# A change to a kernel

A Trainium2 kernel in raw Bass for eight cores. Each change is traced through the code before it is run; then its result is given, and at the end why.

## The inputs

From the reference program:

~~~python
D_MODEL = 1024
BATCH = 1
SEQ = 1024
DEPTH = 1
HEAD_DIM = 64
N_HEADS_A = 8
N_HEADS_B = 8
N_KV_B = 2
GQA_GROUP = N_HEADS_B // N_KV_B
D_A = N_HEADS_A * HEAD_DIM
D_B = N_HEADS_B * HEAD_DIM
D_KV_B = N_KV_B * HEAD_DIM
D_MIX = D_A + D_B
SPLITS = (D_A, 2 * D_A, 3 * D_A, 4 * D_A, 4 * D_A + D_B, 4 * D_A + D_B + D_KV_B, 4 * D_A + D_B + 2 * D_KV_B)
D_IN = 4 * D_A + 2 * D_B + 2 * D_KV_B
DIL_PATTERNS = ((128, 1), (512, 4), (2048, 16))
BLOCK = 128
GRID_W = 64
ROPE_THETA = 10000.0
N_BUCKETS = 32
MAX_DISTANCE = 1024
PLE_DIM = 256
EPS = 1e-6
NEG_INF = -1e30
kernel_name = "hybrid_dilated_gqa2drope_encoder_layer"
_drawn_inputs = setup_inputs
def setup_inputs(seed: int = 0) -> dict:
    key = jax.random.key(seed)
    ks = jax.random.split(key, 13)
    f32 = jnp.float32
    x = jax.random.normal(ks[0], (BATCH, SEQ, D_MODEL), f32)
    p = jax.random.normal(ks[1], (DEPTH, BATCH, SEQ, PLE_DIM), f32)
    ln_g = 1.0 + 0.02 * jax.random.normal(ks[2], (DEPTH, D_MODEL), f32)
    w_in = jax.random.normal(ks[3], (DEPTH, D_MODEL, D_IN), f32) * D_MODEL ** -0.5
    qn_a = 1.0 + 0.02 * jax.random.normal(ks[4], (DEPTH, HEAD_DIM), f32)
    kn_a = 1.0 + 0.02 * jax.random.normal(ks[5], (DEPTH, HEAD_DIM), f32)
    qn_b = 1.0 + 0.02 * jax.random.normal(ks[6], (DEPTH, HEAD_DIM), f32)
    kn_b = 1.0 + 0.02 * jax.random.normal(ks[7], (DEPTH, HEAD_DIM), f32)
    w_out = jax.random.normal(ks[8], (DEPTH, D_MIX, D_MODEL), f32) * D_MIX ** -0.5
    w_ple = jax.random.normal(ks[9], (DEPTH, PLE_DIM, D_MODEL), f32) * PLE_DIM ** -0.5
    w_pgate = jax.random.normal(ks[10], (DEPTH, D_MODEL, D_MODEL), f32) * D_MODEL ** -0.5
    rel_bias = 0.5 * jax.random.normal(ks[11], (N_BUCKETS, N_HEADS_A), f32)
    return {"x": x, "p": p, "ln_g": ln_g, "w_in": w_in, "qn_a": qn_a, "kn_a": kn_a,
            "qn_b": qn_b, "kn_b": kn_b, "w_out": w_out, "w_ple": w_ple,
            "w_pgate": w_pgate, "rel_bias": rel_bias}
def setup_inputs(seed=0):
    import zlib
    import numpy as np
    out = dict(_drawn_inputs(seed))
    spreads = {}
    factors = {'ln_g': 8.0,
     'qn_a': 8.0,
     'kn_a': 8.0,
     'qn_b': 8.0,
     'kn_b': 8.0,
     'rel_bias': 2.916,
     'p': 3.567,
     'w_ple': 3.582,
     'w_pgate': 5.101}
    for name, (base, spread) in spreads.items():
        noise = np.random.default_rng([zlib.crc32(name.encode()), seed]).standard_normal(out[name].shape)
        drawn = base * np.exp(spread * noise) if base else spread * noise
        out[name] = __import__('jax').numpy.asarray(drawn.astype(out[name].dtype))
    for name, factor in factors.items():
        out[name] = (out[name] * factor).astype(out[name].dtype)
    return out
~~~

## The kernel

This version passes the check below. Parts that the changes do not touch are left out, as marked.

~~~python
import math
from contextlib import ExitStack
import concourse.bass as bass
import numpy as np
from concourse import mybir
F32 = mybir.dt.float32
F32R = mybir.dt.float32r
ACT = mybir.ActivationFunctionType
ALU = mybir.AluOpType
AX = mybir.AxisListType
CORES = 8
P = 128
SEQ = 1024
D_MODEL = 1024
KT = D_MODEL // P
MT = SEQ // P
HD = 64
NA = NB = 8
NKV = 2
N_BUCKETS, MAX_DISTANCE = 32, 1024
DIL_PATTERNS = ((128, 1), (512, 4), (2048, 16))
RES = 4
NEAR = 64
HALF = SEQ // 2
OWN = HALF // RES
WIN = (HALF + NEAR) // RES
KEYS_A = 2 * OWN + (RES - 1) * WIN
TILES_A = -(-KEYS_A // P)
LAST_A = KEYS_A - (TILES_A - 1) * P
PLE_DIM = 256
GRID_W = 64
EPS = 1e-6
MASKED = 1e30
LAST_M = TILES_A - 1
TILE_ORDER = (LAST_M,) + tuple(range(LAST_M))
assert OWN == P and KEYS_A == 688 and TILES_A == 6 and LAST_A <= HD
STRIP_RUNS = ((RES - 1, WIN), (2, OWN))
STRIP_USED = sum(n * (keys + P - 1) for n, keys in STRIP_RUNS)
STRIP = STRIP_USED + STRIP_USED % 2
QA, KA, VA, GA, QB, KVB, GB = 0, 512, 1024, 1536, 2048, 2560, 2816
RING = 9
WARM_UP, WARM_COLS = 3, 416
STAGES = 6
BIASES = 5
UNITS = NB + NA
OUT_ORDER = [(c, k) for ks in ((4, 5, 6, 7), (0, 1), (2, 3)) for c in range(2) for k in ks]
SLICES = []
# ... lines 48 to 55 left out
S_OUT = len(SLICES)
SLICES += [("out", k, 512 * c, 512, int(k == 3)) for c, k in OUT_ORDER]
S_PLE = len(SLICES)
SLICES += [("ple", k, 512 * c, 512, int(k == 1)) for c in range(2) for k in range(2)]
S_GATE = len(SLICES)
SLICES += [("pgate", k, 512 * c, 512, int(k == KT - 1)) for c in range(2) for k in range(KT)]
NS = len(SLICES)
RING_OUT = RING + 3
S_RAW = S_OUT + RING_OUT
RAW_HT, RAW_KB, RAW_VB = 2, 4, 4
RAW_EARLY = RAW_HT + RAW_KB
RAW = RAW_HT + STAGES + RAW_KB + RAW_VB
ACC1, ACC2, ACC3 = 0, 8, 14
ACC_OUT = 20
EARLY = RING - 3
PREFETCH = {u: EARLY + i for i, u in enumerate((0, 1, 2, 4, 5, 6))}
assert len(PREFETCH) == RING_OUT - EARLY
LATE = 29
LO_DVE = {0} | {s for s in range(S_RAW, NS) if (s - S_OUT) % 2 == 1}
def hi_count(s):
    return sum(q - S_OUT not in PREFETCH.values() for q in range(s + 1))
def lo_count(s):
    return sum((q in LO_DVE) == (s in LO_DVE) for q in range(s + 1))
def hybrid_layer(nc, xT, x_own, pT, ln_g, w_in, qn_a, kn_a, qn_b, kn_b, w_out, w_ple, w_pgate, rel_bias,
                 ident_c, onehot_c, mask_c, cos_c, sin_c, out):
    ctx = ExitStack()
    with ctx:
        def alloc(stack, name, shape, dt=F32):
            return stack.enter_context(nc.sbuf_tensor(name, shape, dt))
        def sem(name):
            return ctx.enter_context(nc.semaphore(name))
        strip_t = nc.dram_tensor("strip_scratch", (NA, STRIP), F32, kind="Internal")
        ident = alloc(ctx, "ident", [P, P])
        ring = alloc(ctx, "w_ring", [P, RING, 2, 512], F32R)
        stage = alloc(ctx, "w_stage", [P, STAGES, 512])
        QAH = alloc(ctx, "QA_high", [P, 2, NA // 2, P], F32R)
        QAL = alloc(ctx, "QA_low", [P, NA // 2, P], F32R)
        QBH = alloc(ctx, "QB_high", [P, NKV, NB // 2, P], F32R)
        gates = alloc(ctx, "gates", [P, D_MODEL])
        small = alloc(ctx, "small", [P, 256])
        gains = alloc(ctx, "gains", [P, 5, HD])
        relb_r = alloc(ctx, "relb_split", [2 * N_BUCKETS, NA], F32R)
        with ExitStack() as st:
            KTA = alloc(st, "KTA", [P, 2, NA // 2, KEYS_A], F32R)
        with ExitStack() as st:
            xnT = alloc(st, "xnT", [P, 2, KT, P], F32R)
            xnew = alloc(st, "xnew", [P, D_MODEL])
# ... lines 103 to 105 left out
        with ExitStack() as st:
            KTB = alloc(st, "KTB", [P, NKV, SEQ], F32R)
# ... lines 108 to 112 left out
        with ExitStack() as st:
            VB = alloc(st, "VB", [P, MT, NKV, 2 * HD], F32R)
# ... lines 115 to 128 left out
        with ExitStack() as st:
            VAT = alloc(st, "VA", [P, TILES_A, NA, 2 * HD], F32R)
        alloc(ctx, "place4", [P, TILES_A * NA * 2 * HD])
        with ExitStack() as st:
            sq = alloc(st, "sq", [P, 2, 512])
            rope_tmp = alloc(st, "rope_tmp", [P, 2, 512])
        with ExitStack() as st:
            probs = alloc(st, "probs", [P, max(2 * SEQ, 3 * KEYS_A)])
        with ExitStack() as st:
            alloc(st, "probs_0", [P, SEQ])
            va_end = alloc(st, "VA_last", [HD, 512])
        alloc(ctx, "place5", [P, max(2 * SEQ, 3 * KEYS_A)])
        with ExitStack() as st:
            tab_k = alloc(st, "tab_k", [P, 4, MT, HD // 2])
        with ExitStack() as st:
            xo = alloc(st, "x_own", [P, D_MODEL])
        alloc(ctx, "place6", [P, D_MODEL])
        tab_q = alloc(ctx, "tab_q", [P, 4, HD // 2])
        with ExitStack() as st:
            cs = alloc(st, "cos_sin", [P, 2, MT, HD // 2])
        with ExitStack() as st:
            QBL = alloc(st, "QB_low", [P, NB // 2, P], F32R)
        alloc(ctx, "place7", [P, 2 * MT * HD // 2])
        with ExitStack() as st:
            hT = alloc(st, "hT", [P, KT, 2 * SEQ + HD], F32R)
        with ExitStack() as st:
            yT = alloc(st, "yT", [P, 2, KT, P], F32R)
            PT = alloc(st, "PT", [P, 2, MT, 2, P], F32R)
            U = alloc(st, "U", [P, BIASES, KEYS_A])
# ... lines 158 to 176 left out
        ps = ctx.enter_context(nc.psum_tensor("ps", [P, 8, 512], F32))
# ... lines 178 to 192 left out
        ones_set = sem("ones_set")
# ... lines 194 to 196 left out
        item_sq, item_red, item_root, item_norm = sem("item_sq"), sem("item_red"), sem("item_root"), sem("item_norm")
        kb_sum, kb_root = sem("kb_sum"), sem("kb_root")
        item_t, item_hi, item_lo = sem("item_t"), sem("item_hi"), sem("item_lo")
        kb_raw, vb_hi, vb_lo, gate_done = sem("kb_raw"), sem("vb_hi"), sem("vb_lo"), sem("gate_done")
        va_end_out, va_end_sum = sem("va_end_out"), sem("va_end_sum")
        va_hi, va_lo = sem("va_hi"), sem("va_lo")
        s_ready, max_done, exp_done = sem("s_ready"), sem("max_done"), sem("exp_done")
        t_ready, pt_hi, pv_done = sem("t_ready"), sem("pt_hi"), sem("pv_done")
        pt_lo = sem("pt_lo")
        ot_out, ot_done, y_ready = sem("ot_out"), sem("ot_done"), sem("y_ready")
        den_inv, gate_div, y_read, y_done = sem("den_inv"), sem("gate_div"), sem("y_read"), sem("y_done")
        yt_ready, yt_hi, yt_lo = sem("yt_ready"), sem("yt_hi"), sem("yt_lo")
        own_in, p_in, p_split = sem("own_in"), sem("p_in"), sem("p_split")
# ... lines 210 to 213 left out
        def x_part(part, k, c0, c1):
            return hT[:, k, part * (SEQ + HD) + c0:part * (SEQ + HD) + c1]
        def ring_slot(s):
            n = s - S_OUT
            if n < 0:
                return ring[:, s % RING]
            slot = n % RING_OUT
            return ring[:, (S_OUT + slot) % RING] if slot < RING else ring_ht[:, slot - RING]
        def stage_slot(s):
            if s < S_RAW:
                return s % STAGES, s // STAGES
            m = (s - S_RAW) % RAW
            if RAW_EARLY <= m < RAW_EARLY + STAGES:
                at = (S_RAW + m - RAW_EARLY) % STAGES
                return at, len([q for q in range(S_RAW) if q % STAGES == at]) + (s - S_RAW) // RAW
            return STAGES + (m if m < RAW_EARLY else m - STAGES), (s - S_RAW) // RAW
        def staged(s):
            w, at = SLICES[s][3], stage_slot(s)[0]
            for place, n in ((stage, STAGES), (raw_ht, RAW_HT), (raw_kb, RAW_KB), (raw_vb, RAW_VB)):
                if at < n:
                    return place[:, at, 0:w]
                at -= n
        def wait_used(eng, s):
            if SLICES[s][4]:
                eng.wait_ge(acc_ready, sum(q[4] for q in SLICES[:s + 1]))
            else:
                eng.wait_ge(w_used, sum(not q[4] for q in SLICES[:s + 1]))
        def wait_split(eng, s):
            eng.wait_ge(w_lo_dve if s in LO_DVE else w_lo_pool, lo_count(s))
        def slot_free(eng, s):
            n = s - S_OUT
            if s < RING:
                return
            if n < RING:
                wait_used(eng, s - RING)
            elif n < RING_OUT:
                eng.wait_ge(acc_ready, ACC_OUT)
            else:
                wait_used(eng, s - RING_OUT)
        def stage_free(eng, s):
# ... lines 254 to 259 left out
            elif m < RAW_EARLY:
                eng.wait_ge(s_ready, NB)
            elif m < RAW_EARLY + STAGES:
                wait_split(eng, S_RAW + m - RAW_EARLY - STAGES)
            elif m < RAW:
                eng.wait_ge(pv_done, NB)
            else:
                wait_split(eng, s - RAW)
        def stage_in(eng, s):
            at, before = stage_slot(s)
            eng.wait_ge(w_in_s[at], 16 * (before + 1))
        N_ITEMS = 10
        STAT_BANKS = ps[:, 6:8, :].rearrange("p b (m d) -> p (b m) d", d=P)
        def strip_bank(b):
            return ps[0:NA, 7 - b % 2, :]
        def item_bank(i):
            return ps[:, 7 - i % 2, :]
        def item_rows(i):
            return slice(0, HD if i == LAST_M else P)
        def stat_of(m):
            return slice(MT, MT + 1) if m == LAST_M else slice(m, m + 1)
        def item_at(step):
            if 2 <= step < 10:
                return step - 2
            return {12: 8, 13: 9}.get(step)
        ROWS = [slice(0, HD), slice(HD, P)]
        def item_highs(i):
            bank = item_bank(i)
            if i < TILES_A:
                n = P if i != TILES_A - 1 else LAST_A
                return [(bank[ROWS[g], :].rearrange("p (j n) -> p j n", n=P)[:, :, 0:n],
                         KTA[ROWS[g], g, :, i * P:i * P + n]) for g in range(2)]
            if i < 8:
                high = QAH if i == 6 else QBH
                return [(bank[ROWS[g], :].rearrange("p (j n) -> p j n", n=P), high[ROWS[r], g])
                        for g in range(2) for r in (g, 1 - g)]
            return [(bank[ROWS[g], :], KTB[ROWS[g], g, 512 * (i - 8):512 * (i - 8) + 512]) for g in range(NKV)]
        def item_lows(i):
            if i < TILES_A:
                return [(src, high, KTA[ROWS[1 - g], g, :, i * P:i * P + src.shape[2]])
                        for g, (src, high) in enumerate(item_highs(i))]
            if i < 8:
                low = QAL if i == 6 else QBL
                return [(src, high, low[ROWS[g]]) for g, (src, high) in enumerate(item_highs(i)[::2])]
            return [(src, high, KTB[ROWS[1 - g], g, 512 * (i - 8):512 * (i - 8) + 512])
                    for g, (src, high) in enumerate(item_highs(i))]
        def unit(u):
            if u < NB:
                return False, u, u // 4, u % 4
            h = u - NB
            return True, h, h % 2, h // 2
        def keys_of(u):
            return KEYS_A if u >= NB else SEQ
        def tiles_of(u):
            return TILES_A if u >= NB else MT
        def rows_of(u, kt):
            return LAST_A if u >= NB and kt == TILES_A - 1 else P
        def probs_of(u):
            if u < NB:
                return probs[:, u % 2 * SEQ:u % 2 * SEQ + SEQ]
            at = (u - NB) % 3 * KEYS_A
            return probs[:, at:at + KEYS_A]
        def probs_before(u):
            return u - 2 if u < NB + 2 else u - 3
        def s_banks(u):
            b = 6 if u % 2 == 0 else 0
            return ps[:, b:b + 2, :].rearrange("p b n -> p (b n)")
        def t_tiles(u, b):
            return range(4 * b, min(4 * b + 4, tiles_of(u)))
        def pt_place(u, b, part):
            n = len(t_tiles(u, b))
            return (ps[:, 2 + b, 0:n * P].rearrange("p (t q) -> p t q", q=P), PT[:, u % 2, 4 * b:4 * b + n, part, :])
        OT_BANK = ps[:, 4, 0:2 * P]
        Y_BANK = ps[:, 5, :].rearrange("p (i d) -> p i d", d=2 * HD)
        def y_cols(g):
            c0 = D_MODEL // 2 + 256 * g if g < 2 else 256 * (g - 2)
            return slice(c0, c0 + 256)
        YT_PARTS = (((4, 5, 6, 7), 2), ((0, 1), 3), ((2, 3), 4))
        YT_BANKS = (6, 6, 1)
        OUT_BANKS = (7, 0)
        def yt_place(n, part):
            blocks = YT_PARTS[n][0]
            bank = ps[:, YT_BANKS[n], :].rearrange("p (j n) -> p j n", n=P)
            return bank[:, blocks[0] % 4:blocks[0] % 4 + len(blocks)], yT[:, part, blocks[0]:blocks[-1] + 1, :]
        PARTS = ((0, 0, 512, 6), (1, 0, 256, 7), (1, 256, 512, 0))
        def gate_bank(n):
            _, c0, c1, bank = PARTS[n]
            return ps[:, bank, 0:c1 - c0]
        def out_cols(n):
            c, c0, c1, _ = PARTS[n]
            return slice(512 * c + c0, 512 * c + c1)
        block = ctx.enter_context(nc.Block())
        @block.sync
        def _(sp):
            def load_slice(s):
                w, k, c0, n, _ = SLICES[s]
                stage_free(sp, s)
                sp.dma_start(staged(s), weights[w][0, k * P:(k + 1) * P, c0:c0 + n])\
                    .then_inc(w_in_s[stage_slot(s)[0]], 16)
# ... lines 359 to 372 left out
            for s in range(3 * KT, S_OUT + RING):
                load_slice(s)
                if s == 5 * KT + 4:
                    sp.wait_ge(strip_add, 3)
                    sp.dma_start(strip_t.ap(), strip_s[:, :]).then_inc(strip_out, 16)
            sp.wait_ge(item_norm, N_ITEMS)
            sp.dma_start(xo[:, :], x_own).then_inc(own_in, 16)
            def load_bias(h):
                if h >= BIASES:
                    sp.wait_ge(max_done, NB + h - BIASES + 1)
                at = f0 = 0
                for n, keys in STRIP_RUNS:
                    sp.dma_start(U[:, h % BIASES, f0:f0 + n * keys].rearrange("p (n k) -> p n k", k=keys),
                                 bass.AP(strip_t, h * STRIP + at, [[1, P], [keys + P - 1, n], [1, keys]]))\
                        .then_inc(u_in[h % BIASES], 16)
                    at += n * (keys + P - 1)
                    f0 += n * keys
# ... lines 390 to 407 left out
        def _(gp):
            n = [0]
            def link(ins):
                n[0] += 1
                ins.then_inc(pool, 1)
                gp.wait_ge(pool, n[0])
            gp.memset(msx, 1.0)
            gp.memset(ones, 1.0).then_inc(ones_set, 1)
            def lo_slice(s):
                if s in LO_DVE:
                    return
                w = SLICES[s][3]
                gp.wait_ge(w_hi, hi_count(s))
                slot = ring_slot(s)
                gp.tensor_tensor(slot[:, 1, 0:w], staged(s), slot[:, 0, 0:w].bitcast(F32),
                                 ALU.subtract).then_inc(w_lo_pool, 1)
            def split_slice(s):
                stage_in(gp, s)
                slot_free(gp, s)
                slot = ring_slot(s)
                link(gp.tensor_copy(slot[:, 0], staged(s)))
                gp.tensor_tensor(slot[:, 1], staged(s), slot[:, 0].bitcast(F32), ALU.subtract).then_inc(w_lo_pool, 1)
            def ot_add(u):
                gp.wait_ge(ot_out, u + 1)
                if u >= 2:
                    gp.wait_ge(y_ready, u - 1)
                gp.tensor_tensor(OTs[:, u % 2, :], OTc[:, u % 2, 0:P], OTc[:, u % 2, P:], ALU.add)\
                    .then_inc(ot_done, 1)
            def divide_gate(g):
                gt = gates[:, y_cols(g)].rearrange("p (i d) -> p i d", d=HD)
                gp.wait_ge(den_inv, g + 1)
                gp.wait_ge(gate_done, 2)
                gp.tensor_tensor(gt, gt, rden[:, 4 * g:4 * g + 4].unsqueeze(2).broadcast_to([P, 4, HD]), ALU.mult)\
                    .then_inc(gate_div, 1)
            def gate_heads(g):
                gp.wait_ge(y_read, g + 1)
                gp.wait_ge(gate_div, g + 1)
                gp.tensor_tensor(ynat[:, y_cols(g)], ysum[:, g % 2, :], gates[:, y_cols(g)], ALU.mult)\
                    .then_inc(y_done, 1)
            def split_p():
                gp.wait_ge(p_in, 16)
                link(gp.tensor_copy(pTr[:, 0], pTs[:, :, :]))
                gp.tensor_tensor(pTr[:, 1], pTs[:, :, :], pTr[:, 0].bitcast(F32), ALU.subtract).then_inc(p_split, 1)
            for s in range(S_OUT + EARLY):
                if s == 3 * KT:
                    gp.wait_ge(bias_in, 48)
                    gp.tensor_copy(onehot[:, :], onehot_in[:, :]).then_inc(onehot_set, 1)
                lo_slice(s)
            for u in range(UNITS):
                if u >= 2:
                    ot_add(u - 2)
                if u % 4 == 3 and u >= 7:
                    gate_heads(u // 4 - 1)
                if u % 4 == 3 and u < UNITS - 1:
                    divide_gate(u // 4)
                if u == 8:
                    split_p()
                if u in PREFETCH:
                    split_slice(S_OUT + PREFETCH[u])
            ot_add(UNITS - 2)
            divide_gate(UNITS // 4 - 1)
            ot_add(UNITS - 1)
# ... lines 470 to 473 left out
        def _(act):
            act.dma_start(gT, ln_g[0].rearrange("(k p) -> p k", p=P), allow_slow_non_contiguous=True)\
                .then_inc(gain_in, 16)
            def hi_slice(s):
                w = SLICES[s][3]
                stage_in(act, s)
                slot_free(act, s)
                act.activation(ring_slot(s)[:, 0, 0:w], staged(s), ACT.Copy).then_inc(w_hi, 1)
# ... lines 482 to 491 left out
            for k in range(KT):
# ... lines 493 to 499 left out
                else:
                    act.wait_ge(x_in[k % 2], 16 * ((k + 1) // 2))
                    act.activation(hT[:, k, 0:SEQ], xst[:, k % 2, :], ACT.Copy, scale=gT[:, k:k + 1]).then_inc(x_hi, 1)
                for s in range(max(3 * k, 1), 3 * k + 3):
                    hi_slice(s)
# ... lines 505 to 516 left out
            def item_squares(i):
                act.wait_ge(raw_dve if i % 2 else raw_act, i // 2 + 1)
                if i >= 2:
                    act.wait_ge(item_red, i - 1)
                rows = item_rows(i)
                act.activation(sq[rows, i % 2, :], raw[rows, i, :], ACT.Square).then_inc(item_sq, 1)
            def item_high(i):
                act.wait_ge(item_t, i + 1)
                if i == 8:
                    act.wait_ge(strip_out, 16)
                for src, dst in item_highs(i):
                    ins = act.activation(dst, src, ACT.Copy)
                ins.then_inc(item_hi, 1)
            item_squares(0)
            item_squares(1)
            for step in range(2 * KT):
# ... lines 533 to 535 left out
                if 1 <= step < 9:
# ... lines 537 to 539 left out
                    act.activation(ss[rows, i, :], ss[rows, i, :], ACT.Sqrt,
                                   bias=eps64[rows, stat_of(i if i < TILES_A else 0)]).then_inc(item_root, 1)
                if step == KT:
                    act.wait_ge(rstd_ready, 1)
                    for b in range(MT // 2):
                        act.wait_ge(acc_ready, ACC2 + b + 1)
                        kv = ps[:, b, :].rearrange("p (t c) -> p t c", t=2)
                        act.activation(rawKB[:, 2 * b:2 * b + 2, :, :].rearrange("p t h d -> p t (h d)"),
                                       kv[:, :, 0:NKV * HD], ACT.Copy).then_inc(kb_raw, 1)
                        for t in range(2):
                            m = 2 * b + t
# ... lines 551 to 572 left out
            def va_high(i):
                m = TILE_ORDER[i]
                act.wait_ge(acc_ready, ACC3 + i + 1)
                rows, src = slice(0, P), ps[:, m, :]
                if m == LAST_M:
                    act.activation(va_end[:, :], ps[HD:, m, :], ACT.Copy).then_inc(va_end_out, 1)
                    act.wait_ge(va_end_sum, 1)
                    rows, src = slice(0, HD), va_end[:, :]
                act.activation(VAT[rows, m, :, 0:HD], src.rearrange("p (h d) -> p h d", d=HD), ACT.Copy,
                               scale=rstd[rows, stat_of(m)]).then_inc(va_hi, 1)
            def exp(u):
                dilated = unit(u)[0]
                act.wait_ge(max_done, u + 1)
                if u >= 2 and not dilated:
                    act.wait_ge(t_ready, 2 * probs_before(u) + 2)
                e = probs_of(u)
                src = e if dilated else s_banks(u)
                act.activation(e, src, ACT.Exp, bias=negmax[:, u:u + 1], scale=-1.0, accum_out=den[:, u:u + 1])\
                    .then_inc(exp_done, 1)
            def pt_high(u, b):
                act.wait_ge(t_ready, 2 * u + b + 1)
                if u >= 2 and b == 0:
                    act.wait_ge(pv_done, u - 1)
                src, dst = pt_place(u, b, 0)
                act.activation(dst, src, ACT.Copy).then_inc(pt_hi, 1)
            def ot_copy(u):
                act.wait_ge(pv_done, u + 1)
                if u >= 2:
                    act.wait_ge(ot_done, u - 1)
                act.activation(OTc[:, u % 2, :], OT_BANK, ACT.Copy).then_inc(ot_out, 1)
            def yt_high(n):
                act.wait_ge(yt_ready, n + 1)
                src, dst = yt_place(n, 0)
                act.activation(dst, src, ACT.Copy).then_inc(yt_hi, 1)
# ... lines 607 to 640 left out
        def _(dv):
            n = [0]
            def link(ins):
                n[0] += 1
                ins.then_inc(dve, 1)
                dv.wait_ge(dve, n[0])
            def lo_slice(s):
                w = SLICES[s][3]
                dv.wait_ge(w_hi, hi_count(s))
                slot = ring_slot(s)
                dv.tensor_tensor(slot[:, 1, 0:w], staged(s), slot[:, 0, 0:w].bitcast(F32),
                                 ALU.subtract).then_inc(w_lo_dve, 1)
            dv.memset(gates[:, 0:512], 0.0).then_inc(warm_set, 1)
            dv.wait_ge(gain_in, 16)
            for k in range(KT):
                for c in range(2 if k == 0 else 1):
                    c0, c1 = (512 * c, 512 * c + 512) if k == 0 else (0, SEQ)
                    dv.wait_ge(x_hi, k + 1 + (c if k == 0 else 1))
                    def low(dst, c0, c1):
                        return dv.scalar_tensor_tensor(out=dst, in0=xst[:, k % 2, c0:c1], scalar=gT[:, k:k + 1],
                                                       in1=x_part(0, k, c0, c1).bitcast(F32),
                                                       op0=ALU.mult, op1=ALU.subtract)
                    if c1 == SEQ:
                        low(hT[:, k, SEQ:SEQ + HD], SEQ - HD, SEQ)
                    low(x_part(1, k, c0, c1), c0, c1).then_inc(x_lo, 1)
                    if k == 0 and c == 0:
                        lo_slice(0)
# ... lines 668 to 691 left out
            for m in range(1, 8, 2):
# ... lines 693 to 698 left out
                else:
                    dv.tensor_copy(raw[:, m, :].rearrange("p (j g d) -> p g j d", g=NKV, d=HD),
                                   ps[:, m, :].rearrange("p (g j d) -> p g j d", g=NKV, d=HD)).then_inc(raw_dve, 1)
            def rope(x1, x2, tab, tmp1, tmp2):
                dv.tensor_tensor(tmp1, x2, tab(1), ALU.mult)
                dv.tensor_tensor(tmp2, x1, tab(2), ALU.mult)
                link(dv.tensor_tensor(x1, x1, tab(0), ALU.mult))
                link(dv.tensor_tensor(x2, x2, tab(3), ALU.mult))
                dv.tensor_tensor(x1, x1, tmp1, ALU.subtract)
                return dv.tensor_tensor(x2, x2, tmp2, ALU.add)
            def item_sums(i):
                dv.wait_ge(item_sq, i + 1)
                rows = item_rows(i)
                dv.tensor_reduce(ss[rows, i, :], sq[rows, i % 2, :].rearrange("p (h d) -> p h d", d=HD), AX.X, ALU.add)\
                    .then_inc(item_red, 1)
# ... lines 714 to 730 left out
            def item_low(i):
                dv.wait_ge(item_hi, i + 1)
                for src, high, dst in item_lows(i):
                    ins = dv.tensor_tensor(dst, src, high.bitcast(F32), ALU.subtract)
                ins.then_inc(item_lo, 1)
            def strip_sum(b):
                n0, n1 = 512 * b, min(512 * b + 512, STRIP)
                dv.wait_ge(strip_mm, b + 1)
                dv.tensor_tensor(strip_s[:, n0:n1], strip_bank(b)[:, 0:n1 - n0], strip_s[:, n0:n1], ALU.add)\
                    .then_inc(strip_add, 1)
            for step in range(2 * KT):
# ... lines 742 to 745 left out
                if step == 1:
                    dv.wait_ge(stat_ready, 1)
                    dv.tensor_reduce(msx[:, 0:MT], STAT_BANKS, AX.X, ALU.add).then_inc(stat_read, 1)
                    dv.wait_ge(stat_read, 1)
                    dv.tensor_copy(msx[0:HD, MT:], msx[P - HD:, MT - 1:MT]).then_inc(stat_sum, 1)
                    dv.wait_ge(stat_sum, 1)
                    link(dv.tensor_scalar(msx, msx, 1.0 / D_MODEL, EPS, ALU.mult, ALU.add))
# ... lines 753 to 766 left out
                if step == KT + 1:
                    dv.wait_ge(kb_raw, MT // 2)
                    dv.wait_ge(dve, n[0])
                    dv.wait_ge(item_norm, 8)
# ... lines 771 to 787 left out
            def va_low(i):
                m = TILE_ORDER[i]
                rows, src = slice(0, P), ps[:, m, :]
                if m == LAST_M:
                    dv.wait_ge(va_end_out, 1)
                    dv.tensor_tensor(va_end[:, :], ps[0:HD, m, :], va_end[:, :], ALU.add).then_inc(va_end_sum, 1)
                    rows, src = slice(0, HD), va_end[:, :]
                dv.wait_ge(va_hi, i + 1)
                dv.scalar_tensor_tensor(out=VAT[rows, m, :, HD:], in0=src.rearrange("p (h d) -> p h d", d=HD),
                                        scalar=rstd[rows, stat_of(m)], in1=VAT[rows, m, :, 0:HD].bitcast(F32),
                                        op0=ALU.mult, op1=ALU.subtract).then_inc(va_lo, 1)
            def largest(u):
                dilated, h, _, _ = unit(u)
                dv.wait_ge(s_ready, u + 1)
                if not dilated:
                    dv.tensor_reduce(negmax[:, u:u + 1], s_banks(u), AX.X, ALU.min).then_inc(max_done, 1)
                    return
                dv.wait_ge(u_in[h % BIASES], 16 * len(STRIP_RUNS) * (h // BIASES + 1))
                dv.wait_ge(t_ready, 2 * probs_before(u) + 2)
                row = U[:, h % BIASES, :]
                bias = bass.AP(row.tensor, row.offset + KEYS_A - 1, [row.ap[0], [-1, KEYS_A]])
                dv.tensor_tensor_reduce(out=probs_of(u), in0=s_banks(u)[:, 0:KEYS_A], in1=bias,
                                        scale=1.0, scalar=3e38, op0=ALU.add, op1=ALU.min,
                                        accum_out=negmax[:, u:u + 1]).then_inc(max_done, 1)
            def pt_low(u, b):
                dv.wait_ge(pt_hi, 2 * u + b + 1)
                src, dst = pt_place(u, b, 1)
                dv.tensor_tensor(dst, src, pt_place(u, b, 0)[1].bitcast(F32), ALU.subtract).then_inc(pt_lo, 1)
            def invert_den(g):
                dv.wait_ge(exp_done, 4 * g + 4)
                dv.reciprocal(rden[:, 4 * g:4 * g + 4], den[:, 4 * g:4 * g + 4]).then_inc(den_inv, 1)
            def y_sums(g):
                dv.wait_ge(y_ready, 4 * g + 4)
                if g >= 2:
                    dv.wait_ge(y_done, g - 1)
                dv.tensor_reduce(ysum[:, g % 2, :].rearrange("p (i d) -> p i d", d=HD),
                                 Y_BANK.rearrange("p i (part d) -> p i d part", part=2), AX.X, ALU.add)\
                    .then_inc(y_read, 1)
            def yt_low(i):
                dv.wait_ge(yt_hi, i + 1)
                src, dst = yt_place(i, 1)
                dv.tensor_tensor(dst, src, yt_place(i, 0)[1].bitcast(F32), ALU.subtract).then_inc(yt_lo, 1)
            for m in range(TILES_A):
                if m == 1:
                    largest(0)
                if m == 3:
                    largest(1)
                if m == TILES_A - 1:
                    largest(2)
                    pt_low(0, 0)
                    pt_low(0, 1)
                va_low(m)
# ... lines 840 to 852 left out
            def add_x(c):
                cols = slice(512 * c, 512 * c + 512)
                dv.wait_ge(acc_ready, ACC_OUT + c + 1)
                if c == 0:
                    dv.wait_ge(own_in, 16)
                dv.tensor_tensor(xnew[:, cols], ps[:, OUT_BANKS[c], :], xo[:, cols], ALU.add).then_inc(xn_add, 1)
            def xn_low():
                for c in range(2):
                    dv.wait_ge(xn_hi, c + 1)
                    dv.tensor_tensor(xnT[:, 1, 4 * c:4 * c + 4, :], ps[:, 2 + c, :].rearrange("p (j n) -> p j n", n=P),
                                     xnT[:, 0, 4 * c:4 * c + 4, :].bitcast(F32), ALU.subtract).then_inc(xn_lo, 1)
# ... lines 864 to 880 left out
        def _(pe):
            def product(dst, lhs, rhs, first, last, skip=False):
                pe.matmul(dst, lhs[0], rhs[0], start=first, stop=False, skip_group_check=skip)
                pe.matmul(dst, lhs[1], rhs[0], start=False, stop=False, skip_group_check=skip)
                return pe.matmul(dst, lhs[0], rhs[1], start=False, stop=last, skip_group_check=skip)
            def product_last(dst, k, rhs, first, last):
                both = hT[:, k, SEQ - HD:SEQ + HD]
                pe.matmul(dst, both, rhs[0], start=first, stop=False)
                return pe.matmul(dst, both, rhs[1], start=False, stop=last)
            def project(s, tiles, bank0, used=True):
                _, k, _, w, done = SLICES[s]
                slot = ring_slot(s)
                for m in tiles:
                    if w == 512:
                        dst, first, signal = ps[:, bank0 + m, :], k == 0, bool(done)
                    else:
                        dst = ps[:, m // 2, w * (m % 2):w * (m % 2) + w]
                        first, signal = k == 0 and m % 2 == 0, done and m % 2 == 1
                    if k == 0:
                        bank_free(s, bank0 + m if w == 512 else m // 2)
                    rhs = [slot[:, part, 0:w] for part in range(2)]
                    if w == 512 and m == LAST_M:
                        ins = product_last(dst, k, rhs, first, k == KT - 1)
                    else:
                        ins = product(dst, [x_part(part, k, m * P, (m + 1) * P) for part in range(2)],
                                      rhs, first, k == KT - 1, w != 512)
                    if signal:
                        ins.then_inc(acc_ready, 1)
                if used and not done:
                    ins.then_inc(w_used, 1)
            def bank_free(s, b):
                if s < 3 * KT:
                    return
                if s < 6 * KT:
                    pe.wait_ge(raw_dve if b % 2 else raw_act, b // 2 + 1)
                elif b < 4:
                    pe.wait_ge(vb_lo, 2 * b + 2)
                else:
                    pe.wait_ge(gate_done, b - 3)
# ... lines 920 to 947 left out
            def strip(b):
                n0, n1 = 512 * b, min(512 * b + 512, STRIP)
                dst = strip_bank(b)[:, 0:n1 - n0]
                if b == 0:
                    pe.wait_ge(bias_in, 48)
                    pe.wait_ge(relb_split, 1)
                    pe.wait_ge(onehot_set, 1)
                    pe.wait_ge(stat_read, 1)
                elif b == 2:
                    pe.wait_ge(item_lo, 1)
                pe.matmul(dst, relb_r[:, :], onehot[:, n0:n1], start=True, stop=True).then_inc(strip_mm, 1)
            def transpose_item(i):
                pe.wait_ge(item_norm, N_ITEMS if i >= 8 else i + 1)
                if i < 3:
                    pe.wait_ge(strip_add, i + 1)
                else:
                    pe.wait_ge(item_lo, i - 1)
                for j in range(4):
# ... lines 966 to 968 left out
                        src = rawKB[:, 4 * (i - 8) + j, :, :].rearrange("p h d -> p (h d)")
                    n = src.shape[0]
                    ins = pe.transpose(item_bank(i)[:, j * P:j * P + n], src, ident[0:n, 0:n])
                ins.then_inc(item_t, 1)
            def scores(u):
                dilated, h, g, pair = unit(u)
                rows = ROWS[g]
                if u == 0:
                    pe.wait_ge(item_lo, N_ITEMS)
                elif u == 1:
                    pe.wait_ge(va_lo, 3)
                else:
                    pe.wait_ge(exp_done if u - 2 < NB else max_done, u - 1)
                for c0 in (0, 512):
                    c1 = min(c0 + 512, keys_of(u))
                    dst = s_banks(u)[:, c0:c1]
                    high, low = (QAH, QAL) if dilated else (QBH, QBL)
                    keys = KTA[:, g, pair, c0:c1] if dilated else KTB[:, g, c0:c1]
                    pe.matmul(dst, high[:, g, pair, :], keys, start=True, stop=False)
                    ins = pe.matmul(dst, low[rows, pair, :], keys[rows], start=False, stop=True)
                ins.then_inc(s_ready, 1)
            pe.wait_ge(ident_in, 16)
            for step in range(2 * KT):
                if item_at(step) is not None:
                    transpose_item(item_at(step))
                if step < KT:
# ... lines 995 to 1007 left out
                elif step < 2 * KT - 3:
                    s = 6 * KT + step - KT
                    wait_split(pe, s)
                    project(s, range(TILES_A), 0)
            def transpose_probs(u):
                pe.wait_ge(exp_done, u + 1)
                for b in range(2):
                    if u >= 1:
                        pe.wait_ge(pt_lo, 2 * (u - 1) + b + 1)
                    elif b == 0:
                        pe.wait_ge(va_lo, 5)
                    for kt in t_tiles(u, b):
                        rows = rows_of(u, kt)
                        ins = pe.transpose(ps[0:rows, 2 + b, (kt % 4) * P:(kt % 4 + 1) * P],
                                           probs_of(u)[:, kt * P:kt * P + rows], ident[:, :])
                    ins.then_inc(t_ready, 1)
            def values(u):
                dilated, h, _, _ = unit(u)
                pe.wait_ge(pt_lo, 2 * u + 2)
                if u == 0:
                    pe.wait_ge(va_lo, TILES_A)
                if u >= 1:
                    pe.wait_ge(ot_out, u)
                for kt in range(tiles_of(u)):
                    rows = slice(0, rows_of(u, kt))
                    v = VAT[rows, kt, h, :] if dilated else VB[rows, kt, h // 4, :]
                    ins = pe.matmul(OT_BANK, v, PT[rows, u % 2, kt, :, :].rearrange("p t q -> p (t q)"),
                                    start=kt == 0, stop=kt == tiles_of(u) - 1)
                ins.then_inc(pv_done, 1)
            def transpose_mix(u):
                pe.wait_ge(ot_done, u + 1)
                if u % 4 == 0 and u:
                    pe.wait_ge(y_read, u // 4)
                pe.transpose(Y_BANK[:, u % 4, :], OTs[:, u % 2, :], ident[:, :]).then_inc(y_ready, 1)
            def transpose_y(n):
                blocks, groups = YT_PARTS[n]
                pe.wait_ge(y_done, groups)
                if n == 1:
                    pe.wait_ge(yt_lo, 1)
                if n == 2:
                    pe.wait_ge(max_done, UNITS)
                for j in blocks:
                    ins = pe.transpose(ps[:, YT_BANKS[n], (j % 4) * P:(j % 4 + 1) * P],
                                       ynat[:, j * P:(j + 1) * P], ident[:, :])
                ins.then_inc(yt_ready, 1)
# ... lines 1053 to 1108 left out
            def embed(c):
                for k in range(2):
                    s = S_PLE + 2 * c + k
                    wait_split(pe, s)
                    slot = ring_slot(s)
                    ins = product(ps[:, 4 + c, :], [pTr[:, part, k, :] for part in range(2)],
                                  [slot[:, part, :] for part in range(2)], k == 0, k == 1)
                    ins.then_inc(acc_ready if SLICES[s][4] else w_used, 1)
            def transpose_xnew(c):
                pe.wait_ge(xn_add, c + 1)
                for j in range(4):
                    ins = pe.transpose(ps[:, 2 + c, j * P:(j + 1) * P],
                                       xnew[:, (4 * c + j) * P:(4 * c + j + 1) * P], ident[:, :])
                ins.then_inc(xn_t, 1)
# ... lines 1123 to 1141 left out
def t5_bucket(rel):
    nb = N_BUCKETS // 2
    max_exact = nb // 2
    ret = np.where(rel > 0, nb, 0)
    n = np.abs(rel)
    nf = np.maximum(n, max_exact).astype(np.float32)
    large = max_exact + (np.log(nf / np.float32(max_exact)) / np.float32(math.log(MAX_DISTANCE / max_exact))
                         * np.float32(nb - max_exact)).astype(np.int32)
    return ret + np.where(n < max_exact, n, np.minimum(large, nb - 1))
def token_segments(core):
    half, r0 = divmod(core, RES)
    own = HALF * half + RES * np.arange(OWN) + r0
    other = HALF * (1 - half) + RES * np.arange(OWN) + r0
    first = (HALF - NEAR) * half
    return [own, other] + [first + RES * np.arange(WIN) + r for r in range(RES) if r != r0]
def token_order(core):
    keys = np.concatenate(token_segments(core))
    rest = np.setdiff1d(np.arange(SEQ), keys)
    full = LAST_M * P
    return np.concatenate([keys[:full], rest[:SEQ - HD - full], keys[full:], rest[SEQ - HD - full:]])
def shape_constants(core):
    segs = token_segments(core)
    rel = np.concatenate([seg[0] - segs[0][0] + RES * (len(seg) - 1 - np.arange(len(seg) + P - 1))
                          for seg in segs[::-1]] + [np.zeros(STRIP - STRIP_USED, dtype=int)])
    onehot = -(t5_bucket(rel)[None, :] == np.arange(N_BUCKETS)[:, None]).astype(np.float32)
    count = sum(((rel % d == 0) & (np.abs(rel) <= w // 2)).astype(int) for w, d in DIL_PATTERNS)
    mask = np.where(count > 0, -np.log(np.maximum(count, 1)), MASKED).astype(np.float32)
    n = HD // 4
    inv = np.float32(10000.0) ** (-np.arange(n, dtype=np.float32) / np.float32(n))
    t = token_order(core)
    ang = np.concatenate([(t // GRID_W)[:, None].astype(np.float32) * inv,
                          (t % GRID_W)[:, None].astype(np.float32) * inv], axis=-1)
    return {"ident_c": np.eye(P, dtype=np.float32), "onehot_c": np.concatenate([onehot, onehot]),
            "mask_c": np.repeat(mask[None, :], NA, axis=0),
            "cos_c": np.cos(ang).astype(np.float32), "sin_c": np.sin(ang).astype(np.float32)}
_SAME = ["ln_g", "w_in", "qn_a", "kn_a", "qn_b", "kn_b", "w_out", "w_ple", "w_pgate", "rel_bias"]
_ORDER = ["xT", "x_own", "pT"] + _SAME + ["ident_c", "onehot_c", "mask_c", "cos_c", "sin_c"]
def kernel(**inputs):
# ... lines 1180 to 1183 left out
    for core in range(CORES):
        order = token_order(core)
        own = order[:OWN]
        arrays = {"xT": x[order].T, "x_own": x[own], "pT": p[own].T}
        arrays.update({name: np.asarray(inputs[name]) for name in _SAME})
        arrays.update(shape_constants(core))
        maps.append({f"{name}_d": np.ascontiguousarray(arrays[name]) for name in _ORDER})
    nc = bacc.Bacc("TRN2", target_bir_lowering=False, num_devices=CORES)
    args = [nc.dram_tensor(name, a.shape, F32, kind="ExternalInput").ap() for name, a in maps[0].items()]
    args.append(nc.dram_tensor("out_d", (OWN, D_MODEL), F32, kind="ExternalOutput").ap())
    hybrid_layer(nc, *args)
    res = run_bass_kernel_spmd(nc, maps, core_ids=list(range(CORES)))
    out = np.empty((1, SEQ, D_MODEL), dtype=np.float32)
    for core in range(CORES):
        out[0, token_order(core)[:OWN]] = res.results[core]["out_d"]
    return out
~~~

## The check

Each version is built for the chip and then run in the instruction-level simulator with its race detector on. The run must end, and the outputs must be finite and agree with the reference within bounds. A version can fail by a data race, a semaphore race, a deadlock, NaN or inf, wrong values, a read of memory that it has not written, or a refusal by the build. The simulator fills memory that was never written with NaN and refuses most reads of bytes that still belong to an earlier tile.

## Change 1, to the kernel above

~~~diff
--- before.py
+++ after.py
@@ -27,6 +27,7 @@
 KEYS_A = 2 * OWN + (RES - 1) * WIN
 TILES_A = -(-KEYS_A // P)
 LAST_A = KEYS_A - (TILES_A - 1) * P
+PAD_A = TILES_A * P
 PLE_DIM = 256
 GRID_W = 64
 EPS = 1e-6
@@ -89,8 +90,9 @@
         ring = alloc(ctx, "w_ring", [P, RING, 2, 512], F32R)
         stage = alloc(ctx, "w_stage", [P, STAGES, 512])
         QAH = alloc(ctx, "QA_high", [P, 2, NA // 2, P], F32R)
-        QAL = alloc(ctx, "QA_low", [P, NA // 2, P], F32R)
+        QAL = alloc(ctx, "QA_low", [P, 2, NA // 2, P], F32R)
         QBH = alloc(ctx, "QB_high", [P, NKV, NB // 2, P], F32R)
+        QBL = alloc(ctx, "QB_low", [P, NKV, NB // 2, P], F32R)
         gates = alloc(ctx, "gates", [P, D_MODEL])
         small = alloc(ctx, "small", [P, 256])
         gains = alloc(ctx, "gains", [P, 5, HD])
@@ -133,22 +135,18 @@
             sq = alloc(st, "sq", [P, 2, 512])
             rope_tmp = alloc(st, "rope_tmp", [P, 2, 512])
         with ExitStack() as st:
-            probs = alloc(st, "probs", [P, max(2 * SEQ, 3 * KEYS_A)])
+            probs = alloc(st, "probs", [P, max(2 * SEQ, 3 * PAD_A)])
         with ExitStack() as st:
             alloc(st, "probs_0", [P, SEQ])
             va_end = alloc(st, "VA_last", [HD, 512])
-        alloc(ctx, "place5", [P, max(2 * SEQ, 3 * KEYS_A)])
+        alloc(ctx, "place5", [P, max(2 * SEQ, 3 * PAD_A)])
         with ExitStack() as st:
             tab_k = alloc(st, "tab_k", [P, 4, MT, HD // 2])
         with ExitStack() as st:
             xo = alloc(st, "x_own", [P, D_MODEL])
         alloc(ctx, "place6", [P, D_MODEL])
         tab_q = alloc(ctx, "tab_q", [P, 4, HD // 2])
-        with ExitStack() as st:
-            cs = alloc(st, "cos_sin", [P, 2, MT, HD // 2])
-        with ExitStack() as st:
-            QBL = alloc(st, "QB_low", [P, NB // 2, P], F32R)
-        alloc(ctx, "place7", [P, 2 * MT * HD // 2])
+        cs = alloc(ctx, "cos_sin", [P, 2, MT, HD // 2])
         with ExitStack() as st:
             hT = alloc(st, "hT", [P, KT, 2 * SEQ + HD], F32R)
         with ExitStack() as st:
@@ -200,6 +198,7 @@
         kb_raw, vb_hi, vb_lo, gate_done = sem("kb_raw"), sem("vb_hi"), sem("vb_lo"), sem("gate_done")
         va_end_out, va_end_sum = sem("va_end_out"), sem("va_end_sum")
         va_hi, va_lo = sem("va_hi"), sem("va_lo")
+        low_zero, pad_zero, va_zero = sem("low_zero"), sem("pad_zero"), sem("va_zero")
         s_ready, max_done, exp_done = sem("s_ready"), sem("max_done"), sem("exp_done")
         t_ready, pt_hi, pv_done = sem("t_ready"), sem("pt_hi"), sem("pv_done")
         pt_lo = sem("pt_lo")
@@ -300,7 +299,7 @@
                         for g, (src, high) in enumerate(item_highs(i))]
             if i < 8:
                 low = QAL if i == 6 else QBL
-                return [(src, high, low[ROWS[g]]) for g, (src, high) in enumerate(item_highs(i)[::2])]
+                return [(src, high, low[ROWS[g], g]) for g, (src, high) in enumerate(item_highs(i)[::2])]
             return [(src, high, KTB[ROWS[1 - g], g, 512 * (i - 8):512 * (i - 8) + 512])
                     for g, (src, high) in enumerate(item_highs(i))]
         def unit(u):
@@ -312,13 +311,13 @@
             return KEYS_A if u >= NB else SEQ
         def tiles_of(u):
             return TILES_A if u >= NB else MT
-        def rows_of(u, kt):
-            return LAST_A if u >= NB and kt == TILES_A - 1 else P
-        def probs_of(u):
+        def padded_of(u):
             if u < NB:
                 return probs[:, u % 2 * SEQ:u % 2 * SEQ + SEQ]
-            at = (u - NB) % 3 * KEYS_A
-            return probs[:, at:at + KEYS_A]
+            at = (u - NB) % 3 * PAD_A
+            return probs[:, at:at + PAD_A]
+        def probs_of(u):
+            return padded_of(u)[:, 0:keys_of(u)]
         def probs_before(u):
             return u - 2 if u < NB + 2 else u - 3
         def s_banks(u):
@@ -413,6 +412,10 @@
                 gp.wait_ge(pool, n[0])
             gp.memset(msx, 1.0)
             gp.memset(ones, 1.0).then_inc(ones_set, 1)
+            def zero_pad(j):
+                if j < 2:
+                    gp.wait_ge(t_ready, 2 * (NB - 2 + j) + 2)
+                gp.memset(probs[:, j * PAD_A + KEYS_A:(j + 1) * PAD_A], 0.0).then_inc(pad_zero, 1)
             def lo_slice(s):
                 if s in LO_DVE:
                     return
@@ -460,6 +463,10 @@
                     gate_heads(u // 4 - 1)
                 if u % 4 == 3 and u < UNITS - 1:
                     divide_gate(u // 4)
+                if u == 0:
+                    zero_pad(2)
+                if u in (NB - 1, NB):
+                    zero_pad(u - NB + 1)
                 if u == 8:
                     split_p()
                 if u in PREFETCH:
@@ -651,6 +658,9 @@
                 dv.tensor_tensor(slot[:, 1, 0:w], staged(s), slot[:, 0, 0:w].bitcast(F32),
                                  ALU.subtract).then_inc(w_lo_dve, 1)
             dv.memset(gates[:, 0:512], 0.0).then_inc(warm_set, 1)
+            for g in range(2):
+                dv.memset(QAL[ROWS[1 - g], g].bitcast(F32), 0.0).then_inc(low_zero, 1)
+                dv.memset(QBL[ROWS[1 - g], g].bitcast(F32), 0.0).then_inc(low_zero, 1)
             dv.wait_ge(gain_in, 16)
             for k in range(KT):
                 for c in range(2 if k == 0 else 1):
@@ -830,6 +840,9 @@
             for m in range(TILES_A):
                 if m == 1:
                     largest(0)
+                if m == 2:
+                    dv.wait_ge(item_t, N_ITEMS)
+                    dv.memset(VAT[HD:, LAST_M].bitcast(F32), 0.0).then_inc(va_zero, 1)
                 if m == 3:
                     largest(1)
                 if m == TILES_A - 1:
@@ -972,9 +985,9 @@
                 ins.then_inc(item_t, 1)
             def scores(u):
                 dilated, h, g, pair = unit(u)
-                rows = ROWS[g]
                 if u == 0:
                     pe.wait_ge(item_lo, N_ITEMS)
+                    pe.wait_ge(low_zero, 4)
                 elif u == 1:
                     pe.wait_ge(va_lo, 3)
                 else:
@@ -985,7 +998,7 @@
                     high, low = (QAH, QAL) if dilated else (QBH, QBL)
                     keys = KTA[:, g, pair, c0:c1] if dilated else KTB[:, g, c0:c1]
                     pe.matmul(dst, high[:, g, pair, :], keys, start=True, stop=False)
-                    ins = pe.matmul(dst, low[rows, pair, :], keys[rows], start=False, stop=True)
+                    ins = pe.matmul(dst, low[:, g, pair, :], keys, start=False, stop=True)
                 ins.then_inc(s_ready, 1)
             pe.wait_ge(ident_in, 16)
             for step in range(2 * KT):
@@ -1011,15 +1024,16 @@
                     project(s, range(TILES_A), 0)
             def transpose_probs(u):
                 pe.wait_ge(exp_done, u + 1)
+                if u >= NB:
+                    pe.wait_ge(pad_zero, min(u - NB + 2, 3))
                 for b in range(2):
                     if u >= 1:
                         pe.wait_ge(pt_lo, 2 * (u - 1) + b + 1)
                     elif b == 0:
                         pe.wait_ge(va_lo, 5)
                     for kt in t_tiles(u, b):
-                        rows = rows_of(u, kt)
-                        ins = pe.transpose(ps[0:rows, 2 + b, (kt % 4) * P:(kt % 4 + 1) * P],
-                                           probs_of(u)[:, kt * P:kt * P + rows], ident[:, :])
+                        ins = pe.transpose(ps[:, 2 + b, (kt % 4) * P:(kt % 4 + 1) * P],
+                                           padded_of(u)[:, kt * P:(kt + 1) * P], ident[:, :])
                     ins.then_inc(t_ready, 1)
             def values(u):
                 dilated, h, _, _ = unit(u)
@@ -1028,10 +1042,11 @@
                     pe.wait_ge(va_lo, TILES_A)
                 if u >= 1:
                     pe.wait_ge(ot_out, u)
+                if u == NB:
+                    pe.wait_ge(va_zero, 1)
                 for kt in range(tiles_of(u)):
-                    rows = slice(0, rows_of(u, kt))
-                    v = VAT[rows, kt, h, :] if dilated else VB[rows, kt, h // 4, :]
-                    ins = pe.matmul(OT_BANK, v, PT[rows, u % 2, kt, :, :].rearrange("p t q -> p (t q)"),
+                    v = VAT[:, kt, h, :] if dilated else VB[:, kt, h // 4, :]
+                    ins = pe.matmul(OT_BANK, v, PT[:, u % 2, kt, :, :].rearrange("p t q -> p (t q)"),
                                     start=kt == 0, stop=kt == tiles_of(u) - 1)
                 ins.then_inc(pv_done, 1)
             def transpose_mix(u):
@@ -1188,7 +1203,7 @@
         arrays.update({name: np.asarray(inputs[name]) for name in _SAME})
         arrays.update(shape_constants(core))
         maps.append({f"{name}_d": np.ascontiguousarray(arrays[name]) for name in _ORDER})
-    nc = bacc.Bacc("TRN2", target_bir_lowering=False, num_devices=CORES)
+    nc = bacc.Bacc("TRN2", target_bir_lowering=False, num_devices=CORES, dynamic_dma_scratch_size=4096)
     args = [nc.dram_tensor(name, a.shape, F32, kind="ExternalInput").ap() for name, a in maps[0].items()]
     args.append(nc.dram_tensor("out_d", (OWN, D_MODEL), F32, kind="ExternalOutput").ap())
     hybrid_layer(nc, *args)
~~~

### Trace

1. Hunks in order.
- `PAD_A = TILES_A * P` = 768.
- `QAL` gains a group axis, and `QBL` becomes its own two-group buffer.
- `probs` and `place5` grow from 2064 to 2304 floats.
- `cs` takes the old place7 alone.
- New semaphores are `low_zero`, `pad_zero` and `va_zero`.
- `item_lows` writes `low[ROWS[g], g]`.
- `padded_of` replaces `rows_of`, and dilated slots now step by 768.
- GpSimd gets `zero_pad` at u = 0, 7 and 8.
- VectorE gets four early memsets and one on `VAT[HD:, LAST_M]`.
- `scores` uses K = 128 for the low product.
- `transpose_probs` and `values` work on full tiles, with new waits.
- The builder gets `dynamic_dma_scratch_size=4096`.

2. Space. `QAL` grows by 4*128*4 = 2048 B per partition. `QBL` adds 2*4*128*4 = 4096 B, while `cs` keeps the 2048 B that place7 had. `probs` adds 240*4 = 960 B. The growth is 7104 B. The Trainium skill's SBUF page puts the descriptor scratch at 16 KiB per partition; if the argument sets that size, 12288 B come back, so the net is 5184 B less than before. The full total cannot be formed because allocations are left out. That scratch serves software descriptors from GpSimd; the printed DMAs are issued by `sp` and `act`.

3. Low query halves. `QAL[ROWS[1 - g], g]` and `QBL[ROWS[1 - g], g]` are [64, 4, 128], zeroed by VectorE before its first wait for a load. For g = 0 the memset covers partitions 64..127 and `item_low` later writes 0..63; for g = 1 the halves swap. Together they fill all 128 partitions. Neither buffer shares its place now, so no early user of `cs` is overwritten. `low_zero` receives four increments from one engine, and `scores(0)` waits for 4 after `item_lo` 10. Every later `scores` follows on the same PE queue.

4. Does the wider low product change the score? The rows of `low` outside ROWS[g] are zero. The keys there are the low parts from `item_lows`, `KTA[ROWS[1 - g], g]` and likewise in `KTB`. The preceding `high` matmul already reads those 128 key rows, and `item_lo` 10 covers their writes. Zero times finite adds nothing. PSUM destinations are unchanged.

5. Probability slots. Units 0..7 alternate 0..1023 and 1024..2047. Unit 8 writes 0..687, unit 9 writes 768..1455, unit 10 writes 1536..2223, and unit 11 returns to 0. `largest(8)` waits `t_ready` 14, so unit 6 has been read. `largest(9)` and `largest(10)` both have `probs_before` = 7 and wait 16, covering units 6 and 7. Unit 11 waits for unit 8's 18. So the moved slots stay covered, including unit 9, which straddles the regions of both 6 and 7.

6. Pad writes. Pad 2 is floats 2224..2303, written at u = 0 with no wait. Can another tenant of place5 be there? `sq` and `rope_tmp` end at 2048, `probs_0` with `va_end` ends at 1536, and the unit 0..7 slots end at 2048. It is free. Pad 0 is 688..767, last used by unit 6, and `zero_pad(0)` waits `2 * 6 + 2` = 14. Pad 1 is 1456..1535, used by unit 7, and waits 16. `largest` and `exp` use `probs_of`, which stops at 688, so the zeros last through unit 15.

7. `pad_zero` becomes 1 at u = 0 (pad 2), 2 at u = 7 (pad 0), 3 at u = 8 (pad 1). Unit 8 waits 2, unit 9 waits 3, unit 10 waits 3. All increments come from one queue. The completion increment is on the memset itself, and the GPSIMD page of the Trainium skill says write completion means the data landed from all eight cores. Each wait therefore covers its own pad.

8. Can the waits form a cycle? `transpose_probs(8)` now needs GpSimd's u = 7 body: `ot_add(5)`, `gate_heads(0)`, `divide_gate(1)`, then `t_ready` 14. These need `ot_out` 6, `y_read` 1, and `den_inv` 2, hence `exp_done` 8. All stem from units 0..7. `transpose_probs(9)` needs `ot_add(6)`, so `ot_out` 7 and `y_ready` 5, then `t_ready` 16. No data here derives from units 8 or 9. The PE, ScalarE and VectorE unit loops are left out, so the places of `invert_den(1)`, `y_sums(0)` and `transpose_mix(4)` cannot be confirmed; one of them queued behind unit 8 or 9 work could close a cycle. This remains a residual risk.

9. Full last tile. In unit 8, kt = 5 reads padded columns 640..767: 48 probabilities and 80 zeros. The transpose writes 128 rows in bank 3, columns 128..255. `pt_high` and `pt_low` already take all rows, so `PT` rows 48..127 become zero in both parts. The bank guard is still `pt_lo` of the previous unit.

10. `VAT` tile 5. Rows 0..63 come from `va_high(0)` and `va_low(0)`, since `TILE_ORDER` starts with 5. Rows 64..127 had no writer and now get the memset, a [64, 8, 128] operand starting at partition 64. It comes after `va_low(1)` and `item_t` 10, so the item transposes have finished reading their sources. The other place4 tenants are left out, so an unseen reader of these rows cannot be excluded. `values(8)` waits `va_zero` 1, and units before 8 read `VB`. The product is zero times finite for rows 48..127, so nothing reaches the sum and no NaN is read.

11. Operand legality. The memsets write SBUF through `bitcast(F32)`, with starts at 0 or 64 and 4-byte alignment. The matmuls read zeros as F32R, a value with nothing to round. Whether the builder demands an F32R producer for such operands is something the Trainium skill does not say; this is a second residual risk. The full-row transpose uses the 128x128 `ident`, within one bank.

12. Weighing. No printed line yields a race, an unwritten read or a changed value. The riskiest new access is the padded read in `transpose_probs`, closed by `pe.wait_ge(pad_zero, min(u - NB + 2, 3))` together with the `t_ready` waits in `zero_pad`. The remaining doubts are the hidden loop order and a builder check on the bitcast memsets. The forecast is a pass.

Verdict before the run: it passes the check (chance of passing: 77 in 100).

### Result

The version passed the check. It also gave the right result on a Trainium2 chip.

## Why change 1 passed

A near version failed with a data race:

~~~text
RaceCondition: Serialization hazard (Pool instruction with Q7 core 4 writing SBUF partitions 64-79 then Pool instruction with Q7 core 0 writing SBUF partitions 64-79): the earlier instruction is Pool instruction #6 and engine Pool is only synchronized with Pool instructions through #4 when the current instruction issues; two Q7 cores both reading, or both writing, the same 16 SBUF partitions at the same time can corrupt data and hang the Pool engine (seen on trn2 hardware). Make the Pool engine wait for the earlier instruction's completion before it issues the current one.
Earlier instruction:
[cut]
~~~

From that version to this one:

~~~diff
--- before.py
+++ after.py
@@ -413,14 +413,8 @@
             gp.memset(msx, 1.0)
             gp.memset(ones, 1.0).then_inc(ones_set, 1)
-            for g in range(2):
-                gp.memset(QAL[ROWS[1 - g], g].bitcast(F32), 0.0).then_inc(low_zero, 1)
-                gp.memset(QBL[ROWS[1 - g], g].bitcast(F32), 0.0).then_inc(low_zero, 1)
             def zero_pad(j):
                 if j < 2:
                     gp.wait_ge(t_ready, 2 * (NB - 2 + j) + 2)
                 gp.memset(probs[:, j * PAD_A + KEYS_A:(j + 1) * PAD_A], 0.0).then_inc(pad_zero, 1)
-            def zero_values():
-                gp.wait_ge(item_t, N_ITEMS)
-                gp.memset(VAT[HD:, LAST_M].bitcast(F32), 0.0).then_inc(va_zero, 1)
             def lo_slice(s):
                 if s in LO_DVE:
@@ -471,5 +465,4 @@
                     divide_gate(u // 4)
                 if u == 0:
-                    zero_values()
                     zero_pad(2)
                 if u in (NB - 1, NB):
@@ -666,4 +659,7 @@
                                  ALU.subtract).then_inc(w_lo_dve, 1)
             dv.memset(gates[:, 0:512], 0.0).then_inc(warm_set, 1)
+            for g in range(2):
+                dv.memset(QAL[ROWS[1 - g], g].bitcast(F32), 0.0).then_inc(low_zero, 1)
+                dv.memset(QBL[ROWS[1 - g], g].bitcast(F32), 0.0).then_inc(low_zero, 1)
             dv.wait_ge(gain_in, 16)
             for k in range(KT):
@@ -845,4 +841,7 @@
                 if m == 1:
                     largest(0)
+                if m == 2:
+                    dv.wait_ge(item_t, N_ITEMS)
+                    dv.memset(VAT[HD:, LAST_M].bitcast(F32), 0.0).then_inc(va_zero, 1)
                 if m == 3:
                     largest(1)
~~~

The easiest place to break was the engine chosen for the zero fills at partition 64. The settled rule for Pool is that Q7 cores are counted from the operand's start partition. `QAL[ROWS[1 - g], g]` at g = 0 and `VAT[HD:, LAST_M]` start at 64, so on Pool core 0 would write 64-79. A 128-partition operand starting at 0 gives those partitions to core 4. The message names exactly that pair of cores, states the hazard of two writers, and says Pool was synchronized with itself only through #4, not #6.

The near version put these fills on `gp`, with no wait on its own earlier instructions in the lines shown. The likely pair is an early start-0 memset, such as `gp.memset(ones, 1.0)`, and the first `QAL` fill; the message cuts off before naming it, and the shape of `ones` is not printed.

Here `dv.memset(QAL[ROWS[1 - g], g].bitcast(F32), 0.0)`, its `QBL` twin and the `VAT` memset run on VectorE, so no Q7 core touches them. The fills left on Pool take `probs[:, ...]` from partition 0, the same core map as Pool's printed full-tile operations. PE is still ordered by `pe.wait_ge(low_zero, 4)` and `pe.wait_ge(va_zero, 1)`.

The trace in hindsight. The pass was reached without examining the risk that the near version shows: steps 1 and 3 place the fills on VectorE but never test why that engine matters, and step 7 checks Pool completion, not which core owns which partitions.

Step 11 is false in "The memsets write SBUF through `bitcast(F32)`": the five VectorE memsets do, while the three `zero_pad` memsets write `probs` with no bitcast.

The other numbers recount correctly, among them 7104 B, 5184 B, pads 688..767, 1456..1535 and 2224..2303, and waits 14, 16 and 18. Steps 8 and 10 rested partly on left-out loop order and tenants. The pass settles the possible cycle, the F32R producer doubt and, as far as the detector sees, the unseen reader.

To carry over. When a change adds Pool compute on an operand that starts at a partition other than 0, count the Q7 cores from that start and check that Pool waits for, or drains, earlier Pool instructions that gave the same 16 partitions to another core in the same direction (both reading, or both writing), or that the work sits on another engine.
